# A change to a kernel

A Trainium2 kernel in Tile. Each change is traced through the code before it is run; then its result is given, and at the end why.

## The inputs

From the reference program:

~~~python
D_MODEL = 1024
BATCH = 1
SEQ = 1024
DEPTH = 2
GRID_W = 64
EPS = 1e-6
ROPE_THETA = 10000.0
Q_BLOCK = 128
MLA_HEADS = 6
MLA_NOPE = 64
MLA_ROPE = 32
MLA_V = 64
MLA_QK = MLA_NOPE + MLA_ROPE
Q_LORA = 256
KV_LORA = 128
MLA_WIDTH = MLA_HEADS * MLA_V
NA_HEADS = 6
NA_DIM = 64
NA_WIDTH = NA_HEADS * NA_DIM
NA_KR_MAX = 8
NA_KC = 16
DIFF_HEADS = 4
DIFF_QK = 32
DIFF_V = 2 * DIFF_QK
DIFF_WIDTH = DIFF_HEADS * DIFF_V
MIX_WIDTH = MLA_WIDTH + NA_WIDTH + DIFF_WIDTH
IN_SIZES = (Q_LORA, KV_LORA, MLA_ROPE, 3 * NA_WIDTH, 3 * DIFF_WIDTH, MLA_WIDTH, NA_WIDTH, DIFF_WIDTH)
N_IN = sum(IN_SIZES)
IN_SPLITS = tuple(sum(IN_SIZES[:i + 1]) for i in range(len(IN_SIZES) - 1))
kernel_name = "hybrid_mla_natten_diff_encoder"
_drawn_inputs = setup_inputs
def setup_inputs(seed: int = 0) -> dict:
    key = jax.random.key(seed)
    ks = jax.random.split(key, 24)
    f32 = jnp.float32
    L = DEPTH
    def nrm(k, shape, s):
        return jax.random.normal(k, shape, f32) * s
    def gain(k, shape):
        return 1.0 + 0.05 * jax.random.normal(k, shape, f32)
    return {
        "x": jax.random.normal(ks[0], (BATCH, SEQ, D_MODEL), f32),
        "c": jax.random.normal(ks[1], (BATCH, D_MODEL), f32),
        "ada_w": nrm(ks[2], (L, D_MODEL, 3 * D_MODEL), 0.5 * D_MODEL ** -0.5),
        "ada_b": nrm(ks[3], (L, 3 * D_MODEL), 0.02),
        "norm_g": gain(ks[4], (L, D_MODEL)),
        "w_in": nrm(ks[5], (L, D_MODEL, N_IN), D_MODEL ** -0.5),
        "q_lat_g": gain(ks[6], (L, Q_LORA)),
        "w_uq": nrm(ks[7], (L, Q_LORA, MLA_HEADS * MLA_QK), Q_LORA ** -0.5),
        "kv_lat_g": gain(ks[8], (L, KV_LORA)),
        "w_ukv": nrm(ks[9], (L, KV_LORA, MLA_HEADS * (MLA_NOPE + MLA_V)), KV_LORA ** -0.5),
        "mla_q_g": gain(ks[10], (L, MLA_QK)),
        "mla_k_g": gain(ks[11], (L, MLA_QK)),
        "na_q_g": gain(ks[12], (L, NA_DIM)),
        "na_k_g": gain(ks[13], (L, NA_DIM)),
        "na_rpb": nrm(ks[14], (L, NA_HEADS, 2 * NA_KR_MAX - 1, 2 * NA_KC - 1), 0.1),
        "diff_q_g": gain(ks[15], (L, DIFF_QK)),
        "diff_k_g": gain(ks[16], (L, DIFF_QK)),
        "lam_q1": nrm(ks[17], (L, DIFF_QK), 0.1),
        "lam_k1": nrm(ks[18], (L, DIFF_QK), 0.1),
        "lam_q2": nrm(ks[19], (L, DIFF_QK), 0.1),
        "lam_k2": nrm(ks[20], (L, DIFF_QK), 0.1),
        "subln_g": gain(ks[21], (L, DIFF_V)),
        "w_out": nrm(ks[22], (L, MIX_WIDTH, D_MODEL), MIX_WIDTH ** -0.5),
    }
def setup_inputs(seed=0):
    import zlib
    import numpy as np
    out = dict(_drawn_inputs(seed))
    spreads = {}
    factors = {'ada_b': 4.734,
     'norm_g': 7.898,
     'q_lat_g': 8.0,
     'w_uq': 4.107,
     'kv_lat_g': 8.0,
     'mla_q_g': 8.0,
     'mla_k_g': 8.0,
     'na_q_g': 8.0,
     'na_k_g': 8.0,
     'na_rpb': 8.0,
     'diff_q_g': 8.0,
     'diff_k_g': 8.0,
     'lam_q1': 8.0,
     'lam_k1': 8.0,
     'lam_q2': 8.0,
     'lam_k2': 8.0,
     'subln_g': 8.0}
    for name, (base, spread) in spreads.items():
        noise = np.random.default_rng([zlib.crc32(name.encode()), seed]).standard_normal(out[name].shape)
        drawn = base * np.exp(spread * noise) if base else spread * noise
        out[name] = __import__('jax').numpy.asarray(drawn.astype(out[name].dtype))
    for name, factor in factors.items():
        out[name] = (out[name] * factor).astype(out[name].dtype)
    return out
~~~

## The kernel

This version passes the check below. Parts that the changes do not touch are left out, as marked.

~~~python
import math
from contextlib import ExitStack
from functools import partial
import numpy as np
import concourse.bass as bass
import concourse.tile as tile
from concourse import mybir
from concourse.masks import make_identity
from concourse._compat import with_exitstack
F32 = mybir.dt.float32
F32R = mybir.dt.float32r
AF = mybir.ActivationFunctionType
ALU = mybir.AluOpType
AX = mybir.AxisListType
S = 1024
D = 1024
NT = 8
EPS = 1e-6
NEG = -1.0e30
N_IN = 3360
C_LAT, C_NA, C_DIFF, C_GATE = 0, 416, 1568, 2336
MLA_H, NA_H, DIFF_H = 6, 6, 4
OPT = dict(
    T=2,
    hl=(1, 3, 5, 7, 9, 11, 13, 15),
    na=dict(lead=4, tlead=6, ahead=3, delay=0.0, step=0.0),
    late=((0, 8, 0, 12, 4), (0, 0, 0, 8, 0)),
    next=dict(banks="FOFOFOFO", lo=(0, 1, 2, 3)),
    norms=(((0, 2), "V"), ((2, 2), "G")), ropes=((0, 2), (2, 2)), nas=(4, 5), vafter=2,
    gate=dict(plan=(6,) * 8 + (3, 2, 3, 3) * 34, turn=(2, 3, 4, 6), stage=(1, 2, 3, 4), defer=1, ev="A"),
    mla=dict(order="nkqKQ", lat="V", p=3, lead=6, setup=0.0, ahead=2, delay=0.0, step=0.0, fstep=0.0, vlag=0.0),
    wo=dict(lead=13.0, step=1.4, dve=()),
)
NA_CHUNKS = [(0, 2), (0, 3), (1, 3), (2, 3), (3, 3), (4, 3), (5, 3), (6, 2)]
@with_exitstack
def hybrid_encoder_kernel(
    ctx: ExitStack,
    tc: tile.TileContext,
    x: bass.AP,
    c: bass.AP,
    ada_w: bass.AP,
    ada_b: bass.AP,
    norm_g: bass.AP,
    w_in: bass.AP,
    q_lat_g: bass.AP,
    w_uq: bass.AP,
    kv_lat_g: bass.AP,
    w_ukv: bass.AP,
# ... lines 49 to 65 left out
    depth: int = 2,
    taps: dict | None = None,
):
    nc = tc.nc
    V, A, G, PE = nc.vector, nc.scalar, nc.gpsimd, nc.tensor
    taps = taps or {}
    A.preload_act_table_set("natural_log_exp_and_others")
    cp = ctx.enter_context(tc.tile_pool(name="cp", bufs=1))
    bp = ctx.enter_context(tc.tile_pool(name="bp", bufs=1))
    ps_s = ctx.enter_context(tc.tile_pool(name="ps_s", bufs=2, space=bass.MemoryType.PSUM))
    ps_1 = ctx.enter_context(tc.tile_pool(name="ps_1", bufs=2, space=bass.MemoryType.PSUM))
    dp = ctx.enter_context(tc.tile_pool(name="dp", bufs=1, space=bass.MemoryType.DRAM))
    xmid = dp.tile([S, D], F32, name="xmid")
    nk_d = dp.tile([128, 8, 384], F32, name="nk_d")
    v_d = dp.tile([8, 128, 6, 128], F32, name="v_d")
    wq_d = dp.tile([128, 3072], F32, name="wq_d")
    rpb_pk = dp.tile([depth * NA_H * 15 + 3, 31], F32, name="rpb_pk")
    rpb_rep = dp.tile([depth * NA_H, 129 * 512], F32, name="rpb_rep")
    count = [0]
    def T(pool, tag, shape, dt=F32, bufs=1):
        count[0] += 1
        return pool.tile(shape, dt, tag=tag, name=f"{tag}_{count[0]}", bufs=bufs)
    class Ring:
        def __init__(self, views):
            self.views, self.i = views, 0
        def __call__(self):
            self.i += 1
            return self.views[(self.i - 1) % len(self.views)]
    def pbig(dt=F32):
        return T(bp, "Pb", [128, 4096], dt)
    def cut(t, *spans):
        return Ring([t[:, a:b] for a, b in spans])
    def rawtile(shape, dt=F32):
        return T(bp, "raw", shape, dt, bufs=2)
    def psS():
        return T(ps_s, "S", [128, 1024], F32, bufs=2)
    def psT():
        return T(ps_1, "T", [128, 512], F32, bufs=OPT["T"])
    def psF():
        return T(ps_1, "F", [128, 512], F32, bufs=1) if OPT["T"] < 3 else psT()
    def psO():
        return T(ps_1, "O", [128, 512], F32, bufs=1)
    def f(ap):
        return ap.bitcast(F32)
    def tap(name, ap):
        if name in taps:
            nc.sync.dma_start(taps[name], ap)
    def copy_act(o, i, scale=1.0):
        A.activation(o, i, AF.Copy, scale=scale)
    ident = T(cp, "ident", [128, 128])
# ... lines 116 to 122 left out
    one = T(cp, "one", [128, 1])
# ... lines 124 to 126 left out
    def token_tiles(ap):
        return ap.rearrange("(r g c) d -> g r c d", g=8, c=8)
# ... lines 129 to 135 left out
    A.activation(ssb, csb, AF.Exp, scale=-1.0)
# ... lines 137 to 139 left out
    hT, hparts = [None, None], [None, None]
    def new_hT():
        for th in range(2):
            if th == 0:
                hparts[0] = [(0, T(bp, "R0", [128, 8, 2, 512], F32R), 8)]
            else:
                hparts[1] = [(4 * i, T(bp, f"R1{i}", [128, 4, 2, 512], F32R), 4) for i in range(2)]
            hT[th] = [t[:, k] for _, t, n in hparts[th] for k in range(n)]
    n1 = [T(bp, t, [128, 3, 1024]) for t in ("n1q", "n1k", "n1v")]
    x0 = [t[:, i] for t in n1 for i in range(3)]
    aux = x0.pop(2)
    stage = [T(bp, "nl", [128, 3328]), T(bp, "nd", [128, 6144])]
    wraw = [rawtile([128, 1024]) for _ in range(2)] + [T(cp, "t4", [128, 1024]), stage[0][:, 2048:3328]]
    wraw = [t[:, 0:832].rearrange("p (k n) -> p k n", k=2) for t in wraw]
    stage = [stage[0][:, i * 1024:(i + 1) * 1024] for i in range(2)] + [stage[1][:, i * 1024:(i + 1) * 1024] for i in range(6)]
# ... lines 155 to 160 left out
    vT = [T(cp, f"vT{l}", [128, 48]) for l in range(depth)]
    mod = [T(cp, f"mod{l}", [128, 24]) for l in range(depth)]
    AT = [T(cp, f"AT{l}", [128, 8]) for l in range(depth)]
    def vec_a(l):
        vr = T(cp, "t2", [128, 640])[0:32, 0:128]
        nc.sync.dma_start(vr[0:24], ada_b[l].rearrange("(a b) -> a b", b=128))
        nc.sync.dma_start(vr[24:32], norm_g[l].rearrange("(a b) -> a b", b=128))
        pv = psT()
        PE.transpose(pv[:, 0:32], vr, ident[0:32, 0:32])
        V.tensor_copy(vT[l][:, 0:32], pv[:, 0:32])
    def vec_b(l):
        vr = T(cp, "t2", [128, 640])[0:8, 0:128]
# ... lines 173 to 179 left out
        for r0, src in ((5, na_q_g), (6, na_k_g), (7, subln_g)):
            for e in range(2):
                nc.sync.dma_start(vr[r0:r0 + 1, e * 64:(e + 1) * 64], src[l:l + 1])
        pv = psO()
        PE.transpose(pv[:, 0:8], vr, ident[0:8, 0:8])
        t = vT[l]
        V.tensor_copy(t[:, 32:40], pv[:, 0:8])
        V.tensor_mul(t[:, 40:41], t[:, 37:38], t[:, 38:39])
# ... lines 188 to 193 left out
    def ada_src(l, j0, nb):
        return ada_w[l].rearrange("(p k) n -> p k n", k=8)[:, :, j0 * 128:(j0 + nb) * 128]
    def ada_scale(l, j=slice(0, 8)):
        V.scalar_tensor_tensor(AT[l][:, j], mod[l][:, 8:16][:, j], 1.0, vT[l][:, 24:32][:, j], ALU.add, ALU.mult)
    def ada_load(i):
        raws = [araw() for _ in range(2)]
        for b in range(2):
            nc.sync.dma_start(raws[b], ada_src(0, 2 * i + 8 * b, 2))
        return raws
    def ada_first(i, raws):
        pm = psO()
        for b in range(2):
            for k in range(2):
                for g in range(4):
                    PE.matmul(pm[g * 32:g * 32 + 32, b * 256:(b + 1) * 256], ssp[:, g * 2 + k], raws[b][:, g * 2 + k],
                              start=(k == 0), stop=(k == 1), skip_group_check=True)
        copy_act(arow, pm)
        pm = psO()
        for j in range(4):
            PE.matmul(pm[:, j:j + 1], arow[:, j * 128:(j + 1) * 128], one, start=True, stop=True)
        for b in range(2):
            js = slice(2 * i + 8 * b, 2 * i + 8 * b + 2)
            V.tensor_tensor(mod[0][:, js], pm[:, 2 * b:2 * b + 2], vT[0][:, js], ALU.add)
        ada_scale(0, slice(2 * i, 2 * i + 2))
    def ada_late(l, j, raw):
        src = ada_src(l, j, 1)
        acc = T(cp, "acc", [128, 128], bufs=2)
        for k in range(8):
            if k % 4 == 0:
                nc.sync.dma_start(raw[:, k:k + 4], src[:, k:k + 4])
            if k == 0:
                V.tensor_scalar(acc, raw[:, 0], ssb[:, 0:1], None, ALU.mult)
            else:
                V.scalar_tensor_tensor(acc, raw[:, k], ssb[:, k:k + 1], acc, ALU.mult, ALU.add)
        pm = psO()
        PE.matmul(pm[:, 0:1], acc, one, start=True, stop=True)
        V.tensor_tensor(mod[l][:, j:j + 1], pm[:, 0:1], vT[l][:, j:j + 1], ALU.add)
    def rstd_newton(dst, ss, n, width):
        w = T(cp, "t2", [128, 640])
        v, y, t = w[:, 0:width], w[:, 128:128 + width], w[:, 256:256 + width]
        V.tensor_scalar(v, ss, 1.0 / n, EPS, ALU.mult, ALU.add)
        A.activation(y, v, AF.Ln)
        A.activation(y, y, AF.Exp, scale=-0.5)
        V.tensor_tensor(t, y, y, ALU.mult)
        V.tensor_tensor(t, t, v, ALU.mult)
        V.tensor_scalar(t, t, -0.5, 1.5, ALU.mult, ALU.add)
        V.tensor_tensor(dst, y, t, ALU.mult)
    def rms_scale(st):
        V.tensor_scalar(st[:, 1:2], st[:, 0:1], 1.0 / D, EPS, ALU.mult, ALU.add)
        A.activation(st[:, 2:3], st[:, 1:2], AF.Ln)
        A.activation(st[:, 2:3], st[:, 2:3], AF.Exp, scale=-0.5)
        V.scalar_tensor_tensor(st[:, 3:4], st[:, 2:3], st[:, 1:2], st[:, 2:3], ALU.mult, ALU.mult)
        V.tensor_scalar(st[:, 3:4], st[:, 3:4], -0.5, 1.5, ALU.mult, ALU.add)
        V.tensor_tensor(st[:, 4:5], st[:, 2:3], st[:, 3:4], ALU.mult)
    def norm_tile(l, tt, xt, xr, hbuf):
        h = hbuf.rearrange("p (k n) -> p k n", k=8)
        st = T(cp, "st", [128, 8], bufs=2)
        A.activation(h, xt.rearrange("p (k n) -> p k n", k=8), AF.Square, accum_out=st[:, 0:1])
        rms_scale(st)
        V.tensor_scalar(xr, xt, st[:, 4:5], None, ALU.mult)
        for k0 in (0, 4):
            ps = psT().rearrange("p (k n) -> p k n", k=4)
            for k in range(4):
                PE.transpose(ps[:, k], xr[:, (k0 + k) * 128:(k0 + k + 1) * 128], ident)
            for k in range(4):
                j = k0 + k
                A.activation(h[:, j], ps[:, k], AF.Identity, bias=mod[l][:, j:j + 1], scale=AT[l][:, j:j + 1])
        th, tq = tt // 4, tt % 4
        for k0, t, n in hparts[th]:
# ... lines 263 to 265 left out
            V.tensor_tensor(lo, h[:, k0:k0 + n], f(hi), ALU.subtract)
    def load_block(l, kp, c0, n, piece, raw=None, o=512, loaded=False, act=False, lo=()):
        raw = rawtile([128, 2, 512]) if raw is None else raw
        pieces = []
        if not loaded:
            nc.sync.dma_start(raw[:, :, 0:n], w_rows(l, kp, c0, n))
        for kk in range(2):
            p = piece()
            if act:
                copy_act(p[:, 0:n], raw[:, kk, 0:n])
            else:
                V.tensor_copy(p[:, 0:n], raw[:, kk, 0:n])
            (V if 2 * kp + kk in lo else G).tensor_tensor(p[:, o:o + n], raw[:, kk, 0:n], f(p[:, 0:n]), ALU.subtract)
            pieces.append((p[:, 0:n], p[:, o:o + n]))
        return pieces
    def load_chunk(l, c0, n, piece, raws=(None,) * 4, loaded=(), **kw):
        pieces = []
        for kp in range(4):
            pieces += load_block(l, kp, c0, n, piece, raws[kp], loaded=kp in loaded, **kw)
        return pieces
    def w_rows(l, kp, c0, n):
        return w_in[l, kp * 256:(kp + 1) * 256, c0:c0 + n].rearrange("(k p) n -> p k n", p=128)
    vec_a(0)
    w_sg = T(bp, "sg", [128, 8, 1024], F32R)
    w_ring = Ring([w_sg[:, i] for i in range(8)])
    w_first = [[None] * 8]
    def start_rms(tt):
        st = T(cp, "st", [128, 8], bufs=2)
        A.activation(psS(), x0[tt], AF.Square, accum_out=st[:, 0:1])
        rms_scale(st)
        V.tensor_scalar(x0[tt], x0[tt], st[:, 4:5], 0.0, ALU.mult, ALU.add)
    def start_turn(th, k):
        ps = psF() if k % 3 == 2 else psT()
        for t in range(4):
            PE.transpose(ps[:, t * 128:(t + 1) * 128], x0[th * 4 + t][:, k * 128:(k + 1) * 128], ident)
        copy_act(stage[k].rearrange("p (g r c) -> p g r c", g=8, c=8)[:, :, th * 8:th * 8 + 8],
                 ps.rearrange("p (r g c) -> p g r c", g=8, c=8))
    def start_mod(th, k):
        h = stage[k][:, th * 512:(th + 1) * 512]
        A.activation(hT[th][k][:, 0], h, AF.Identity, bias=mod[0][:, k:k + 1], scale=AT[0][:, k:k + 1])
        A.activation(h, h, AF.Identity, bias=mod[0][:, k:k + 1], scale=AT[0][:, k:k + 1])
        (G if (th * 8 + k) in OPT['hl'] else V).tensor_tensor(hT[th][k][:, 1], h, f(hT[th][k][:, 0]), ALU.subtract)
    def start_project(k, tts):
        w = w_first[0]
        for tt in tts:
            hi, lo = (hT[tt // 4][k][:, i, tt % 4 * 128:(tt % 4 + 1) * 128] for i in range(2))
            PE.matmul(banks[tt], hi, w[k][0], start=(k == 0), stop=False)
            PE.matmul(banks[tt], hi, w[k][1], start=False, stop=False)
            PE.matmul(banks[tt], lo, w[k][0], start=False, stop=(k == 7))
    for tt in range(8):
        nc.sync.dma_start(x0[tt], x_n[tt])
        start_rms(tt)
        if tt % 4 == 3:
            for k in range(8):
                start_turn(tt // 4, k)
    for i in range(4):
        raws = ada_load(i)
        w_first[0][2 * i:2 * i + 2] = load_block(0, i, C_LAT, 416, w_ring, wraw[i], act=True)
        ada_first(i, raws)
        if i == 0:
            new_hT()
            banks = [psS(), psS()]
            banks = [s[:, a:a + 416] for s in banks for a in (0, 512)] + [b()[:, 0:416] for b in (psT, psT, psF)]
        for k in (2 * i, 2 * i + 1):
            for th in (1, 0):
                start_mod(th, k)
            start_project(k, (4, 5, 6, 0, 1, 2, 3))
    vec_b(0)
    banks.append(psO()[:, 0:416])
    for k in range(8):
        start_project(k, (7,))
    ropet = T(cp, "rope", [128, 8, 32])
    for t in range(8):
        src = rope[:, t].rearrange("(r g c) n -> r c g n", r=2, c=8)
        for r in range(2):
            nc.scalar.dma_start(ropet[t * 16 + r * 8:t * 16 + r * 8 + 8], src[r])
    cmask = T(cp, "cmask", [128, 24])
    rmask = T(cp, "rmask", [128, 16])
    def na_masks():
        rm = T(cp, "t2", [128, 640])[:, 0:32]
        cm = lambda o, *ap: bass.AP(tensor=colmask.tensor, offset=colmask.offset + o, ap=[list(i) for i in ap])
        nc.sync.dma_start(cmask, cm(8 * 64, (0, 16), (64, 8), (1, 24)))
        for half in range(2):
            nc.sync.dma_start(rm[half * 64:(half + 1) * 64], cm(half * (48 * 64 + 32), (128, 8), (0, 8), (1, 32)))
        G.tensor_copy(rmask, rm.rearrange("p (j two) -> p j two", two=2)[:, :, 0])
    def rpb_pack():
        for i in range(depth):
            nc.scalar.dma_start(rpb_pk[i * NA_H * 15:(i + 1) * NA_H * 15], na_rpb[i, :, :, 48:79].rearrange("h a b -> (h a) b"))
        nc.scalar.dma_start(rpb_pk[depth * NA_H * 15:], na_rpb[0, 0, 0:3, 48:79])
    def rpb_copies(i):
        base, pk = rpb_rep[i], rpb_pk[i * 15:i * 15 + 1]
        for c, n, run in ((0, 7, 513), (7, 1, 536)):
            dst = bass.AP(tensor=base.tensor, offset=base.offset + 513 * c, ap=[[8 * 512 + 31, 16], [513, n], [1, run]])
            src = bass.AP(tensor=pk.tensor, offset=pk.offset, ap=[[0, 16], [0, n], [1, run]])
            nc.scalar.dma_start(dst, src)
    late = [(0, j) for j in range(16, 24)] + [(1, j) for j in range(24) if depth > 1]
    late_raw, evicted = [None], [None]
    def late_step(n=1):
        for _ in range(n):
            if late:
                if late_raw[0] is None:
                    late_raw[0] = Ring([T(cp, "t4", [128, 8, 128])])
                if evicted[0] is None:
                    ada_late(*late.pop(0), late_raw[0]())
                else:
                    with tc.issue_after(evicted[0].ins):
                        ada_late(*late.pop(0), late_raw[0]())
    for l in range(depth):
        lam_init = 0.8 - 0.6 * math.exp(-0.3 * l)
# ... lines 375 to 379 left out
        piece = Ring([Wsg[:, i] for i in range(8)] + [Wpb[:, i] for i in range(4)])
        piece.i = 8 * len(w_first)
        gpiece = Ring([Wpb[:, i] for i in range(4)])
        def proj_chunk(c0, n, evict, side=None, piece=piece, o=512, steps=8, banks=()):
            pieces = w_first.pop() if w_first else load_chunk(l, c0, n, piece, o=o)
            for tt in range(8):
                th, tq = tt // 4, tt % 4
# ... lines 387 to 397 left out
        def sumsq(ps, n, dsts, there=False):
            sq = ps if there else T(cp, "t2", [128, 640])
            ins = A.activation(sq[:, 0:n], ps, AF.Square)
            for lo_, hi_, w, dst in dsts:
                V.tensor_reduce(dst, sq[:, lo_:hi_].rearrange("p (g w) -> p g w", w=w), AX.X, ALU.add)
            return ins
# ... lines 404 to 406 left out
        def ev_lat(tt, ps):
            evicted[0] = V.tensor_copy(nlat[:, tt], ps)
            sq = T(cp, "t2", [128, 640])
            for i, (a, b) in enumerate(((0, 256), (256, 384), (384, 416))):
                A.activation(sq[:, a:b], ps[:, a:b], AF.Square, accum_out=st_lat[:, i, tt:tt + 1])
        st_d = T(cp, "st_d", [128, 8, 16])
        def ev_dqk(tt, ps):
            evicted[0] = V.tensor_copy(nd[:, tt, 0:512], ps)
            ins = sumsq(ps, 512, [(0, 512, 32, st_d[:, tt])])
            if tt >= 2:
                with tc.issue_after(ins.ins):
                    rpb_copies(l * NA_H + tt - 2)
            elif tt == 0 and l == 0:
                with tc.issue_after(ins.ins):
                    rpb_pack()
# ... lines 422 to 431 left out
        for i, (a, b) in ((1, (256, 384)), (0, (0, 128)), (0, (128, 256))):
            src = nlat[:, :, a:b]
            G.tensor_tensor(src, src, rs_lat[:, i].unsqueeze(2).to_broadcast([128, 8, b - a]), ALU.mult)
        def rope_table(dst, gain, scale):
            cosb, sinb = ropet[:, :, 0:16], ropet[:, :, 16:32]
            for i, (tb, col, s) in enumerate(((cosb, 0, scale), (cosb, 16, scale), (sinb, 0, scale), (sinb, 16, -scale))):
                gcol = gain[:, col:col + 16].unsqueeze(1).to_broadcast([128, 8, 16])
                V.scalar_tensor_tensor(dst[:, :, i * 16:(i + 1) * 16], tb, s, gcol, ALU.mult, ALU.mult)
        def rope_apply(eng, dst, src, tb, tmp, shape):
            m = shape
            cb = tb[:, :, 0:32].unsqueeze(2).to_broadcast([128, 8, m, 32])
            sb = tb[:, :, 32:64].unsqueeze(2).to_broadcast([128, 8, m, 32])
            t1, t2 = tmp
            eng.tensor_tensor(t1, src, cb, ALU.mult)
            eng.tensor_tensor(t2, src, sb, ALU.mult)
            eng.tensor_tensor(dst[..., 0:16], t1[..., 0:16], t2[..., 16:32], ALU.add)
            eng.tensor_tensor(dst[..., 16:32], t1[..., 16:32], t2[..., 0:16], ALU.add)
# ... lines 449 to 462 left out
        def latent_t(kc):
            pt = psS()
            for t in range(8):
                PE.transpose(pt[:, t * 128:(t + 1) * 128], nlat[:, t, kc * 128:(kc + 1) * 128], ident)
            return pt
# ... lines 468 to 484 left out
        def k_norm():
            V.tensor_tensor(st_k, st_k, st_lat[:, 2].unsqueeze(2).to_broadcast([128, 8, 6]), ALU.add)
            rstd_newton(rs_k.rearrange("p a b -> p (a b)"), st_k.rearrange("p a b -> p (a b)"), 96, 48)
            nc.sync.dma_start(nk_d, nk_t)
# ... lines 489 to 507 left out
        def ev_dv(tt, ps):
            copy_act(nd[:, tt, 512:768], ps)
# ... lines 510 to 514 left out
        def rope_src(side, h0, n):
            return nd[:, :, side * 256 + h0 * 64:side * 256 + (h0 + n) * 64].rearrange("p t (m d) -> p t m d", d=32)
# ... lines 517 to 533 left out
        def chain(fn):
            if chained[0] is None:
                ins = fn()
            else:
                with tc.issue_after(chained[0]):
                    ins = fn()
            chained[0] = ins.ins
        obox = {}
        events = []
        def at(key, *fns):
            for fn in fns:
                events.append((key, len(events), fn))
        def run_events():
            for _, _, fn in sorted(events, key=lambda e: e[:2]):
                fn()
            events.clear()
        def transpose_plain(src_cols, dst, n, act):
            pt = psT()
            for i in range(n):
                ins = PE.transpose(pt[:, i * 128:(i + 1) * 128], src_cols(i), ident)
            pv = pt[:, 0:n * 128].rearrange("p (k n) -> p k n", n=128)
            if act:
                copy_act(dst, pv)
            else:
                V.tensor_copy(dst, pv)
            return ins
        def transpose_split(src_cols, hi4, lo4, n):
            pt = psT()
            for i in range(n):
                PE.transpose(pt[:, i * 128:(i + 1) * 128], src_cols(i), ident)
            pv = pt[:, 0:n * 128].rearrange("p (k n) -> p k n", n=128)
            copy_act(hi4, pv)
            V.tensor_tensor(lo4, pv, f(hi4), ALU.subtract)
# ... lines 567 to 586 left out
        def diff_form(h, i):
# ... lines 588 to 590 left out
            box = {}
            def stage():
                box["st"] = env["st"]()
                st = box["st"].rearrange("p (t a b d) -> p t a b d", t=8, a=2, b=2)
                s1 = src[:, :, m].unsqueeze(2).to_broadcast([128, 8, 2, 32])
                hi = st[:, :, 0] if side == 0 else st[:, :, :, 0]
                lo = st[:, :, 1] if side == 0 else st[:, :, :, 1]
                V.tensor_copy(hi, s1)
                G.tensor_tensor(lo, s1, f(hi), ALU.subtract)
            def turn(th):
                if th == 0:
                    env["f"][h, side, m] = env["fr"]()
                ps = psT()
                def pe():
                    for t in range(4):
                        c = (th * 4 + t) * 128
                        ins = PE.transpose(ps.bitcast(F32R)[:, t * 128:(t + 1) * 128], box["st"][:, c:c + 128], identr)
                    return ins
                chain(pe)
                copy_act(env["f"][h, side, m][:, th * 512:(th + 1) * 512], ps)
                env["turned"] += th
            return stage, turn
        class DiffItem:
            def __init__(self, i):
                self.h, self.qt = i // 8, i % 8
                self.o = slice(64 * (i % 2), 64 * (i % 2) + 64)
                self.stt = T(cp, "sm", [128, 8], bufs=8)
            def scores(self, m):
                h, stt = self.h, self.stt
                q, k = env["f"][h, 0, m], env["f"][h, 1, m]
                ps = psS()
                def pe():
                    for a in range(2):
                        ins = PE.matmul(ps[:, a * 512:(a + 1) * 512], q[:, self.qt * 128:(self.qt + 1) * 128],
                                        k[:, a * 512:(a + 1) * 512], start=True, stop=True)
                    return ins
                chain(pe)
                V.tensor_reduce(stt[:, m:m + 1], ps, AX.X, ALU.max, negate=True)
                p = env["p1"][h] if m else env["p0"][h]()
                A.activation(p, ps.rearrange("p (k n) -> p k n", k=8), AF.Exp, bias=stt[:, m:m + 1],
                             accum_out=stt[:, 2 + m:3 + m])
                V.reciprocal(stt[:, 4 + m:5 + m], stt[:, 2 + m:3 + m])
                if m == 0:
                    G.tensor_scalar(p, p, stt[:, 4:5], 0.0, ALU.mult, ALU.add)
                    self.p = p
                else:
                    V.tensor_tensor(stt[:, 5:6], stt[:, 5:6], env["nlam"], ALU.mult)
                    V.scalar_tensor_tensor(self.p, p, stt[:, 5:6], self.p, ALU.mult, ALU.add)
            def turn(self):
                self.pt = env["pt"]()
                for kh in range(2):
                    ps = psT()
                    def pe():
                        for i in range(4):
                            ins = PE.transpose(ps[:, i * 128:(i + 1) * 128], self.p[:, kh * 4 + i], ident)
                        return ins
                    chain(pe)
                    copy_act(self.pt[:, kh * 4:kh * 4 + 4], ps.rearrange("p (k n) -> p k n", n=128))
        def diff_values(pair):
            v = nd[:, :, 512 + pair[0].h * 64:576 + pair[0].h * 64]
            qs = slice(pair[0].qt // 2 * 128, (pair[0].qt // 2 + 1) * 128)
            def pe():
                for k in range(8):
                    for it in pair:
                        ins = PE.matmul(env["O"][it.o, qs], v[:, k], it.pt[:, k], start=(k == 0), stop=(k == 7),
                                        skip_group_check=True)
                return ins
            chain(pe)
        def diff_norm(h):
            A.activation(env["tmp"][0], env["O"], AF.Square)
        def diff_norm2(h):
            y, O, e = env["tmp"][0], env["O"], h % 2
            own, other = slice(64 * e, 64 * e + 64), slice(64 - 64 * e, 128 - 64 * e)
            pss = psT()
            chain(lambda: PE.matmul(pss, blk, y, start=True, stop=True))
            A.activation(y, pss, AF.Ln, bias=epst, scale=1.0 / 64)
            A.activation(y, y, AF.Exp, scale=-0.5)
            V.tensor_tensor(y[own], O[own], y[own], ALU.mult)
            z = T(cp, "t2", [128, 640])[:, 0:512]
            V.tensor_tensor(z[own], O[other], y[other], ALU.mult)
            g = sg[own, 6 + h // 2].rearrange("p (t two n) -> p two t n", two=2, n=128)
            for half, w in ((e, y), (1 - e, z)):
                G.tensor_tensor(g[:, half], g[:, half], w[own].rearrange("p (t n) -> p t n", n=128), ALU.mult)
        sg = T(bp, "sg", [128, 8, 1024])
        gw = {}
        def gate_weights(j):
            raw = env["raw"].rearrange("p (k n) -> p k n", k=8)
            c0 = C_GATE + j * 128
            nc.sync.dma_start(raw, w_in[l, :, c0:c0 + 128].rearrange("(k p) n -> p k n", p=128))
            gw[j] = []
            for half in range(2):
                w = gpiece().rearrange("p (l k n) -> p l k n", l=2, k=4)
                V.tensor_copy(w[:, 0], raw[:, half * 4:half * 4 + 4])
                G.tensor_tensor(w[:, 1], raw[:, half * 4:half * 4 + 4], f(w[:, 0]), ALU.subtract)
                gw[j].append(w)
        def gate_unit(j, th):
# ... lines 687 to 706 left out
            else:
                G.tensor_tensor(g, g, w, ALU.mult)
            yield True
        def gate_stream(order):
            gate_weights(order[0])
            for i, j in enumerate(order):
                if i + 1 < len(order):
                    gate_weights(order[i + 1])
                else:
                    while env["turned"] < 4 * DIFF_H:
                        yield True
                    nq_weights()
                for th in range(2):
# ... lines 720 to 722 left out
        def gates(n):
            due[0] += n
            if due[1]:
                due[1] -= 1
                return
            while due[0] > 0:
                due[0] -= 1
                end = next(stream, stream)
                if end is stream or end:
                    due[1] = OPT["gate"]["defer"] - 1
                    return
        st_n = T(cp, "st_d", [128, 8, 16])[:, 0:6].rearrange("p a b -> p (a b)").rearrange("p (a b) -> p a b", b=12)
        rs_n = T(cp, "rs_d", [128, 8, 16])[:, 0:6].rearrange("p a b -> p (a b)").rearrange("p (a b) -> p a b", b=12)
        n1 = {}
        def nq_weights():
            n1["q"] = T(bp, "n1q", [128, 8, 384])
            raws = n1["q"].rearrange("p t n -> p (t n)").rearrange("p (i k n) -> p i k n", k=2, n=256)
            places = [t[:, i * 512:(i + 1) * 512] for t in env["st"].views for i in range(2)]
            places += [Wp[:, i * 512:(i + 1) * 512] for i in range(4)]
            n1["w"] = load_chunk(l, C_NA, 256, Ring(places), [raws[:, i] for i in range(4)], o=256)
        def nq_unit(tt):
            th, ts_ = tt // 4, slice(tt % 4 * 128, (tt % 4 + 1) * 128)
            ps = (psT if env["done"] else psF)()[:, 0:256]
            for k in range(8):
                for i, (a, b) in enumerate(((0, 0), (0, 1), (1, 0))):
                    chain(partial(PE.matmul, ps, hT[th][k][:, a, ts_], n1["w"][k][b], start=(k == 0 and i == 0),
                                  stop=(k == 7 and i == 2)))
                    if (k, i) != (7, 2):
                        yield
            V.tensor_copy(n1["q"][:, tt, 0:256], ps)
            sumsq(n1["q"][:, tt, 0:256], 256, [(0, 256, 64, st_n[:, tt, 0:4])])
            yield True
        env, due = diff_setup(), [0, 0]
        stream = gate_stream((6, 7, 0, 1, 2, 3, 4, 5))
        items = [DiffItem(i) for i in range(8 * DIFF_H)]
        forms_of = [[diff_form(h, i) for i in range(4)] for h in range(DIFF_H)]
        plan = list(OPT["gate"]["plan"])
        for i in range(4):
            stage, turn = forms_of[0][i]
            stage()
            gates(plan.pop(0))
            turn(0)
            gates(plan.pop(0))
            turn(1)
        n = len(items)
        for i in range(-1, n + 1):
            q, nxt = i % 8, forms_of[i // 8 + 1] if 0 <= i < 8 * DIFF_H - 8 else None
            if i + 1 < n:
                items[i + 1].scores(0)
            gates(plan.pop(0))
            if i + 1 < n:
                items[i + 1].scores(1)
            gates(plan.pop(0))
            if i > 1 and i % 2 == 0:
                diff_values(items[i - 2:i])
            gates(plan.pop(0))
            if nxt and q in OPT["gate"]["stage"]:
                nxt[OPT["gate"]["stage"].index(q)][0]()
            if 0 <= i < n:
                items[i].turn()
            gates(plan.pop(0))
            if nxt and q in OPT["gate"]["turn"]:
                for th in range(2):
                    nxt[OPT["gate"]["turn"].index(q)][1](th)
            if i > 0 and i % 8 == 0:
                diff_norm(i // 8 - 1)
            if i > 1 and i % 8 == 1:
                diff_norm2(i // 8 - 1)
        gates(16)
        diff_norm2(DIFF_H - 1)
        env["done"] = True
        while next(stream, stream) is not stream:
            pass
        tap(f"sg_{l}", sg)
        if l == 0:
            na_masks()
        Wnd = T(bp, "nd", [128, 6, 1024], F32R)
        nq, nk, nv = n1["q"], T(bp, "n1k", [128, 8, 384]), T(bp, "n1v", [128, 8, 384])
        def ev_nqk(tt, ps):
            evicted[0] = V.tensor_copy(nq[:, tt, 256:384], ps[:, 0:128])
            V.tensor_copy(nk[:, tt], ps[:, 128:512])
            sumsq(ps, 512, [(0, 512, 64, st_n[:, tt, 4:12])])
        def ev_nv(tt, ps):
            copy_act(nv[:, tt], ps)
        if late:
            late_raw[0] = Ring([T(cp, "t4", [128, 8, 128]), nl[:, 2048:3072].rearrange("p (k n) -> p k n", k=8)])
        wide = [Wnd[:, i] for i in range(6)] + [Wpb[:, 2 + i] for i in range(2)]
        proj_chunk(C_NA + 256, 512, ev_nqk, piece=Ring(wide), steps=OPT["late"][l][3])
        evicted[0] = None
        rstd_newton(rs_n.rearrange("p a b -> p (a b)"), st_n.rearrange("p a b -> p (a b)"), 64, 96)
# ... lines 813 to 815 left out
        def na_table(h):
            t = rawtile([128, 768]) if h % 2 else T(cp, "t4", [128, 768])
            tr, te, ti = (t[:, i:i + 384] for i in (0, 384, 0))
            base = rpb_rep[l * NA_H + h]
            src = bass.AP(tensor=base.tensor, offset=base.offset + 7 * 31 + 7, ap=[[512, 128], [31, 16], [1, 24]])
            nc.sync.dma_start(tr.rearrange("p (j y) -> p j y", y=24), src)
            te, ti = (v.rearrange("p (d j x) -> p d j x", d=3, x=8) for v in (te, ti))
            for d in range(3):
                G.tensor_tensor(te[:, d], tr.rearrange("p (j y) -> p j y", y=24)[:, :, d * 8:d * 8 + 8],
                                rmask.unsqueeze(2).to_broadcast([128, 16, 8]), ALU.add)
            G.tensor_tensor(ti, te, cmask.rearrange("p (d x) -> p d x", x=8).unsqueeze(2).to_broadcast([128, 3, 16, 8]), ALU.add)
            return t[:, 384:768], t[:, 0:384]
        def na_forms(h, part=(0, 1)):
            e = h % 2
            hs = slice(h * 64, (h + 1) * 64)
            m, o = (64, 0) if e else (0, 64)
            gq = vT[l][m:m + 64, 40:41]
            q, khi, klo = (forms[:, 3 * e + i] for i in range(3))
            ps_ = slice((h // 2) * 128, (h // 2 + 1) * 128)
            for th in range(2 if 0 in part else 0):
                ns = slice(th * 512, (th + 1) * 512)
                ps = psF()
                for t in range(4):
                    PE.transpose(ps[:, t * 128:(t + 1) * 128], nq[:, th * 4 + t, ps_], ident)
                A.activation(q[m:m + 64, ns], ps[m:m + 64], AF.Copy, scale=gq)
                V.scalar_tensor_tensor(q[o:o + 64, ns], ps[m:m + 64], gq, f(q[m:m + 64, ns]), ALU.mult, ALU.subtract)
            if 1 not in part:
# ... lines 843 to 848 left out
            for th in range(2):
                ns = slice(th * 512, (th + 1) * 512)
                ps = psF()
                for t in range(4):
                    PE.transpose(ps[:, t * 128:(t + 1) * 128], kn[:, th * 4 + t].rearrange("p h d -> p (h d)"), ident)
                copy_act(khi[:, ns], ps)
                V.tensor_tensor(klo[:, ns], ps, f(khi[:, ns]), ALU.subtract)
        def na_item(h, p):
# ... lines 857 to 878 left out
            def second():
                pb = box["p"]
                qs = slice(tq * 128, (tq + 1) * 128)
                transpose_plain(lambda i: pb[:, i * 128:(i + 1) * 128], PTf[qb][:, 0:n, qs], n, True)
            def third():
                if p == 1:
                    obox["na", h] = psO()
                O = obox["na", h][:, p // 2 * 128:(p // 2 + 1) * 128]
                for i in range(3):
                    for t in (p - 1, p):
                        c, m = NA_CHUNKS[t]
                        if i < m:
                            PE.matmul(O[t % 2 * 64:t % 2 * 64 + 64], nv[:, c + i, h * 64:(h + 1) * 64],
                                      PTf[qb][:, i, t % 4 * 128:(t % 4 + 1) * 128], start=(i == 0), stop=(i == m - 1),
                                      skip_group_check=True)
            def finish():
                m = 64 * e
                g = sg[m:m + 64, 3 + h // 2].rearrange("p (t two n) -> p two t n", two=2, n=128)
                for half in range(2):
                    O = obox["na", h][half * 64:half * 64 + 64].rearrange("p (t n) -> p t n", n=128)
                    V.tensor_tensor(g[:, half], g[:, half], O, ALU.mult)
            return first, second, ([third] if p % 2 else []) + ([finish] if p == 7 else [])
        def nv_side(tt):
            nonlocal forms
            if tt == OPT["nas"][0]:
                forms = T(bp, "R0", [128, 8, 1024], F32R)
                na_forms(0, (0,))
            if tt == OPT["nas"][1]:
                na_forms(0, (1,))
# ... lines 908 to 950 left out
        def mla_v(h):
            with ExitStack() as after:
                if h < 2:
                    after.enter_context(tc.issue_after(na_late[0].ins))
                nc.gpsimd.dma_start(mla[f"v{h % 2}"], v_d[:, :, h].rearrange("t p d -> p t d"))
# ... lines 956 to 984 left out
        def mla_kn(h):
            kst = mla["kst"]()
            mla["k", h] = kst
            rk = rs_k[:, :, h:h + 1]
            G.tensor_tensor(kst[:, :, 0:64], mla["nk"][:, :, h * 64:(h + 1) * 64], rk.to_broadcast([128, 8, 64]), ALU.mult)
            G.tensor_tensor(kst[:, :, 64:128].rearrange("p t (a d) -> p t a d", a=2),
                            kper.unsqueeze(2).to_broadcast([128, 8, 2, 32]),
                            rk.unsqueeze(3).to_broadcast([128, 8, 2, 32]), ALU.mult)
        def mla_kt(h, th):
            e = h % 2
            ps = psF()
            for t in range(4):
                PE.transpose(ps[:, t * 128:(t + 1) * 128], mla["k", h][:, th * 4 + t], ident)
            hi, lo = (forms[:, (6, 4)[e] + i, th * 512:(th + 1) * 512] for i in range(2))
            copy_act(hi, ps)
            V.tensor_tensor(lo, ps, f(hi), ALU.subtract)
        def mla_item(h, qt):
# ... lines 1002 to 1006 left out
            def first():
                ps = psS()
                for a in range(2):
                    o, ks = ps[:, a * 512:(a + 1) * 512], slice(a * 512, (a + 1) * 512)
                    PE.matmul(o, qhi[:, ts_], khi[:, ks], start=True, stop=False)
                    PE.matmul(o, qhi[:, ts_], klo[:, ks], start=False, stop=False)
                    PE.matmul(o, qlo[:, ts_], khi[:, ks], start=False, stop=True)
                stt = T(cp, "sm", [128, 8], bufs=8)
                rs = mla["rs_q"][:, h, qt:qt + 1]
                V.tensor_reduce(stt[:, 0:1], ps, AX.X, ALU.max, negate=True)
                V.tensor_tensor(stt[:, 3:4], stt[:, 0:1], rs, ALU.mult)
                p = att_p()
                A.activation(p, ps, AF.Exp, bias=stt[:, 3:4], scale=rs, accum_out=stt[:, 1:2])
                V.reciprocal(stt[:, 2:3], stt[:, 1:2])
                mla["g"] = G.tensor_scalar(p, p, stt[:, 2:3], 0.0, ALU.mult, ALU.add)
                box["p"] = p
            def second():
                if "PT" not in mla:
                    mla["PT"] = {}
                if b not in mla["PT"]:
                    mla["PT"][b] = T(bp, f"R1{b}", [128, 2, 8, 256], F32R)
                PT = mla["PT"][b]
                for kh in range(2):
                    ks = slice(kh * 4, kh * 4 + 4)
                    transpose_split(lambda i: box["p"][:, (kh * 4 + i) * 128:(kh * 4 + i + 1) * 128],
                                    PT[:, 0, ks, qs], PT[:, 1, ks, qs], 4)
            def pv(k):
                if k == 0:
                    box["o"] = psO()[:, 0:256]
                for hl in range(2):
                    PE.matmul(box["o"], mla[f"v{e}"][:, k], mla["PT"][b][:, hl, k], start=(k == 0 and hl == 0), stop=(k == 7 and hl == 1))
            def finish():
                O = box["o"]
                u = T(cp, "t2", [128, 640])[:, 0:256]
                m, o = (64, 0) if e else (0, 64)
                copy_act(u[m:m + 64], O[o:o + 64])
                V.tensor_tensor(u[m:m + 64], O[m:m + 64], u[m:m + 64], ALU.add)
                g = sg[m:m + 64, h // 2, (qt // 2) * 256:(qt // 2 + 1) * 256]
                (V if h == MLA_H - 1 and qt == 7 else G).tensor_tensor(g, g, u[m:m + 64], ALU.mult)
            return first, second, ([partial(pv, k) for k in range(8)] + [finish] if qt % 2 else [])
        wo = {}
        wo_t = {}
        def load_wo(i):
            if i == 0:
                t = T(bp, "n1v", [128, 3, 1024], F32R)
                wo_t["s"] = [t[:, j] for j in range(3)] + mla["free"]
                wo_t["x"] = mla["x"]
            if i == 5:
                t = T(bp, "nl", [128, 3, 1024], F32R)
                wo_t["s"] += [t[:, j] for j in range(3)] + [T(cp, "t4", [128, 1024], F32R)] + mla["free_v"]
            k, raw, (hi, lo) = (4, 5, 6, 7, 3, 0, 1, 2)[i], wo_t["x"][:, i % 2], wo_t["s"][2 * i:2 * i + 2]
            nc.sync.dma_start(raw, w_out[l, k * 128:(k + 1) * 128])
            V.tensor_copy(hi, raw)
            (V if i in OPT["wo"]["dve"] else G).tensor_tensor(lo, raw, f(hi), ALU.subtract)
            wo[k] = (hi, lo)
        def make_gb():
            gb = wo_t["x"][:, 2]
            dg = rawtile([128, 1024])
            ones, dg = dg[:, 0:128], dg[:, 128:1024].rearrange("p (a n) -> p a n", n=128)
            with tc.issue_after(mla["g"].ins):
                G.memset(ones, 1.0)
            for hf in range(2):
                ps = psF()
                for j in range(4):
                    d = dg[:, hf * 3 + j % 4]
                    G.tensor_scalar(d, ident, mod[l][:, 16 + hf * 4 + j:17 + hf * 4 + j], 0.0, ALU.mult, ALU.add)
                    PE.matmul(ps[:, j * 128:(j + 1) * 128], ones, d, start=True, stop=True)
                copy_act(gb[:, hf * 512:(hf + 1) * 512], ps)
        na_tabs, na_late = {}, [None]
        pos = 0
        def h_na(h, p, o):
            def table():
                na_tabs[h] = na_table(h)
            at(p - o["tlead"], table)
            if h:
                at(p - o["lead"], lambda: na_forms(h))
        def h_mla(h, p, o):
            if h == 0:
                at(p - o["lead"] + o["setup"], mla_setup)
            fns = {"n": partial(mla_kn, h), "q": partial(mla_q, h, 0), "k": partial(mla_kt, h, 0), "Q": partial(mla_q, h, 1),
                   "K": partial(mla_kt, h, 1)}
            fns = [fns[i] for i in o["order"]]
            for i, fn in enumerate(fns):
                at(p - o["lead"] + i * o["fstep"], fn)
            at(p + o["vlag"], partial(mla_v, h))
        for kind, heads, make, hook in (("na", NA_H, na_item, h_na),
                                        ("mla", MLA_H, mla_item, h_mla)):
            o = OPT[kind]
            for h in range(heads):
                hook(h, pos, o)
                for qt in range(8):
                    first, second, third = make(h, qt)
                    start = pos - o["ahead"]
                    at(start, first)
                    at(pos + 0.5, second)
                    for i, fn in enumerate(third):
                        at(pos + 0.6 + o["delay"] + (i + 1) * o["step"], fn)
                    pos += 1
        for i in range(7):
            at(pos - OPT["wo"]["lead"] + i * OPT["wo"]["step"], partial(load_wo, i))
        at(pos - 4, make_gb)
        run_events()
        load_wo(7)
        tap(f"mix_{l}", sg)
        gb = wo_t["x"][:, 2]
        ring1 = cut(pbig(), (0, 1024), (1024, 2048), (2048, 3072), (3072, 4096))
        if l + 1 < depth:
            ada_scale(l + 1)
            new_hT()
            w_raw = [wo_t["x"][:, i].rearrange("p (k n) -> p k n", k=2) for i in range(2)] + [None] * 2
            for kp in range(2):
                nc.sync.dma_start(w_raw[kp][:, :, 0:416], w_rows(l + 1, kp, C_LAT, 416))
        for tt in range(8):
            xt = ring1()
            nc.sync.dma_start(xt, x_t[tt] if l == 0 else xm_t[tt])
            ps = psS()
            for half in (1, 0):
                mx = rawtile([128, 2, 4, 128], F32R)
                src = sg[:, half * 4:half * 4 + 4, tt * 128:(tt + 1) * 128]
                V.tensor_copy(mx[:, 0], src)
                G.tensor_tensor(mx[:, 1], src, f(mx[:, 0]), ALU.subtract)
                for k in (3, 0, 1, 2):
                    w = wo[half * 4 + k]
                    first, last = half == 1 and k == 3, half == 0 and k == 2
                    for n in range(2):
                        o, ns = ps[:, n * 512:(n + 1) * 512], slice(n * 512, (n + 1) * 512)
# ... lines 1133 to 1143 left out
        if l + 1 < depth:
            w_sg = T(bp, "sg", [128, 8, 1024], F32R)
            w_first = [load_chunk(l + 1, C_LAT, 416, Ring([w_sg[:, i] for i in range(8)]), w_raw, loaded=range(2), lo=OPT["next"]["lo"])]
_INS = ["x", "c", "ada_w", "ada_b", "norm_g", "w_in", "q_lat_g", "w_uq", "kv_lat_g", "w_ukv", "mla_q_g", "mla_k_g",
        "na_q_g", "na_k_g", "na_rpb", "diff_q_g", "diff_k_g", "lam_q1", "lam_k1", "lam_q2", "lam_k2", "subln_g",
        "w_out"]
def constants():
    inv = np.float32(10000.0) ** (-np.arange(0, 32, 2, dtype=np.float32) / np.float32(32))
    ang = np.arange(S, dtype=np.float32)[:, None] * inv.astype(np.float32)[None, :]
    t = np.concatenate([np.cos(ang), np.sin(ang)], axis=1).astype(np.float32)
    rope = np.ascontiguousarray(t.reshape(8, 128, 32).transpose(1, 0, 2))
    cq, ck = np.arange(64)[:, None], np.arange(64)[None, :]
    start = np.clip(cq - 8, 0, 48)
    m = np.where((ck >= start) & (ck < start + 16), 0.0, NEG).astype(np.float32)
    cs, sn = np.cos(ang).T.astype(np.float32), np.sin(ang).T.astype(np.float32)
    ropeq = np.ascontiguousarray(np.concatenate([np.ones((64, S), np.float32), cs, cs, -sn, sn], axis=0))
    return rope, ropeq, np.ascontiguousarray(np.concatenate([m, m], axis=0))
def host_arrays(inputs):
    arrays = {}
    for name in _INS:
        a = np.asarray(inputs[name])
        if name == "x":
            a = a[0]
        if name == "na_rpb":
            a = np.pad(a, ((0, 0), (0, 0), (0, 0), (48, 48)))
        arrays[name] = np.ascontiguousarray(a)
    arrays["rope_t"], arrays["ropeq"], arrays["colmask"] = constants()
    return arrays
def kernel(**inputs):
# ... lines 1173 to 1176 left out
    for name, a in host_arrays(inputs).items():
        arrays[f"in_{name}_dram"] = a
        args.append(nc.dram_tensor(f"in_{name}_dram", a.shape, F32, kind="ExternalInput").ap())
    args.append(nc.dram_tensor("out_0_dram", (S, D), F32, kind="ExternalOutput").ap())
# ... lines 1181 to 1185 left out
~~~

## The check

Each version is built for the chip and then run in the instruction-level simulator with its race detector on. The run must end, and the outputs must be finite and agree with the reference within bounds. A version can fail by a data race, a semaphore race, a deadlock, NaN or inf, wrong values, a read of memory that it has not written, or a refusal by the build. The simulator fills memory that was never written with NaN and refuses most reads of bytes that still belong to an earlier tile. Tile gives a tile its slot at its first write; tiles of one tag take their slots in the order in which the code first writes them, while other ready work may be reordered; a deadlock over slots is found when the kernel is built. The race detector takes semaphore waits and drains, with what follows from them, as order. Queue order serves between TensorE's matmuls and transposes, except in the row-tile case below; on another engine it does not order a compute instruction's write after an earlier compute instruction's read, whatever the distance. It also counts as data races, when nothing orders them, two engines on one PSUM bank and 32-partition quadrant, reads included; two matmuls from different row tiles of one tiling mode into one bank and quadrant; and two Pool instructions in which different Q7 cores both read or both write the same 16 partitions, the cores being counted from each operand's start partition. A wait on an engine's compute instruction covers its earlier compute instructions. Most reads of SBUF or PSUM bytes last written under another tensor's name are refused, padding included.

## Change 1, to the kernel above

~~~diff
--- before.py
+++ after.py
@@ -27,7 +27,7 @@
     late=((0, 8, 0, 12, 4), (0, 0, 0, 8, 0)),
     next=dict(banks="FOFOFOFO", lo=(0, 1, 2, 3)),
     norms=(((0, 2), "V"), ((2, 2), "G")), ropes=((0, 2), (2, 2)), nas=(4, 5), vafter=2,
-    gate=dict(plan=(6,) * 8 + (3, 2, 3, 3) * 34, turn=(2, 3, 4, 6), stage=(1, 2, 3, 4), defer=1, ev="A"),
+    gate=dict(plan=(6,) * 8 + (3, 2, 3, 3) * 34, turn=(2, 3, 4, 6), stage=(1, 2, 3, 5), defer=1, ev="A"),
     mla=dict(order="nkqKQ", lat="V", p=3, lead=6, setup=0.0, ahead=2, delay=0.0, step=0.0, fstep=0.0, vlag=0.0),
     wo=dict(lead=13.0, step=1.4, dve=()),
 )
@@ -225,9 +225,15 @@
                 V.tensor_scalar(acc, raw[:, 0], ssb[:, 0:1], None, ALU.mult)
             else:
                 V.scalar_tensor_tensor(acc, raw[:, k], ssb[:, k:k + 1], acc, ALU.mult, ALU.add)
-        pm = psO()
-        PE.matmul(pm[:, 0:1], acc, one, start=True, stop=True)
-        V.tensor_tensor(mod[l][:, j:j + 1], pm[:, 0:1], vT[l][:, j:j + 1], ALU.add)
+        late_end()
+        late_acc.append((l, j, acc))
+    late_acc = []
+    def late_end():
+        if late_acc:
+            l, j, acc = late_acc.pop()
+            pm = psO()
+            PE.matmul(pm[:, 0:1], acc, one, start=True, stop=True)
+            V.tensor_tensor(mod[l][:, j:j + 1], pm[:, 0:1], vT[l][:, j:j + 1], ALU.add)
     def rstd_newton(dst, ss, n, width):
         w = T(cp, "t2", [128, 640])
         v, y, t = w[:, 0:width], w[:, 128:128 + width], w[:, 256:256 + width]
@@ -291,7 +297,10 @@
     w_first = [[None] * 8]
     def start_rms(tt):
         st = T(cp, "st", [128, 8], bufs=2)
-        A.activation(psS(), x0[tt], AF.Square, accum_out=st[:, 0:1])
+        if tt % 2:
+            V.tensor_tensor_reduce(psS(), x0[tt], x0[tt], 1.0, 0.0, ALU.mult, ALU.add, st[:, 0:1])
+        else:
+            A.activation(psS(), x0[tt], AF.Square, accum_out=st[:, 0:1])
         rms_scale(st)
         V.tensor_scalar(x0[tt], x0[tt], st[:, 4:5], 0.0, ALU.mult, ALU.add)
     def start_turn(th, k):
@@ -302,8 +311,8 @@
                  ps.rearrange("p (r g c) -> p g r c", g=8, c=8))
     def start_mod(th, k):
         h = stage[k][:, th * 512:(th + 1) * 512]
-        A.activation(hT[th][k][:, 0], h, AF.Identity, bias=mod[0][:, k:k + 1], scale=AT[0][:, k:k + 1])
-        A.activation(h, h, AF.Identity, bias=mod[0][:, k:k + 1], scale=AT[0][:, k:k + 1])
+        V.tensor_scalar(h, h, AT[0][:, k:k + 1], mod[0][:, k:k + 1], ALU.mult, ALU.add)
+        copy_act(hT[th][k][:, 0], h)
         (G if (th * 8 + k) in OPT['hl'] else V).tensor_tensor(hT[th][k][:, 1], h, f(hT[th][k][:, 0]), ALU.subtract)
     def start_project(k, tts):
         w = w_first[0]
@@ -320,7 +329,7 @@
                 start_turn(tt // 4, k)
     for i in range(4):
         raws = ada_load(i)
-        w_first[0][2 * i:2 * i + 2] = load_block(0, i, C_LAT, 416, w_ring, wraw[i], act=True)
+        w_first[0][2 * i:2 * i + 2] = load_block(0, i, C_LAT, 416, w_ring, wraw[i])
         ada_first(i, raws)
         if i == 0:
             new_hT()
@@ -770,24 +779,24 @@
             if i + 1 < n:
                 items[i + 1].scores(0)
             gates(plan.pop(0))
+            if nxt and q in OPT["gate"]["stage"]:
+                nxt[OPT["gate"]["stage"].index(q)][0]()
+            if i > 1 and q == 1:
+                diff_norm2(i // 8 - 1)
             if i + 1 < n:
                 items[i + 1].scores(1)
             gates(plan.pop(0))
             if i > 1 and i % 2 == 0:
                 diff_values(items[i - 2:i])
+                if q == 0:
+                    diff_norm(i // 8 - 1)
             gates(plan.pop(0))
-            if nxt and q in OPT["gate"]["stage"]:
-                nxt[OPT["gate"]["stage"].index(q)][0]()
             if 0 <= i < n:
                 items[i].turn()
             gates(plan.pop(0))
             if nxt and q in OPT["gate"]["turn"]:
                 for th in range(2):
                     nxt[OPT["gate"]["turn"].index(q)][1](th)
-            if i > 0 and i % 8 == 0:
-                diff_norm(i // 8 - 1)
-            if i > 1 and i % 8 == 1:
-                diff_norm2(i // 8 - 1)
         gates(16)
         diff_norm2(DIFF_H - 1)
         env["done"] = True
@@ -1111,6 +1120,7 @@
         gb = wo_t["x"][:, 2]
         ring1 = cut(pbig(), (0, 1024), (1024, 2048), (2048, 3072), (3072, 4096))
         if l + 1 < depth:
+            late_end()
             ada_scale(l + 1)
             new_hT()
             w_raw = [wo_t["x"][:, i].rearrange("p (k n) -> p k n", k=2) for i in range(2)] + [None] * 2
~~~

### Trace

1. Hunks in order.
- H1: `stage` becomes (1, 2, 3, 5); `turn` stays (2, 3, 4, 6). Touches `env["st"]` ring views and `env["fr"]` forms.
- H2: `ada_late` defers its matmul and `mod` write to `late_end`; tags `acc` (bufs=2) and `O` (bufs=1), `mod[l]`.
- H3: odd `tt` in `start_rms` uses `V.tensor_tensor_reduce` into `psS()` and `st[:, 0:1]`.
- H4: `start_mod` modulates `h` in place on V, then ACT copies to the F32R `hT`.
- H5: the first `load_block` drops `act=True`; V writes `w_sg` pieces from `wraw`.
- H6: in the diff loop, staging, `diff_norm` and `diff_norm2` move earlier in the trip; `env["O"]`, `env["tmp"][0]`, tags `T`, `t2`.
- H7: `late_end()` before `ada_scale(l + 1)`.

2. H2, count of late steps. `late` holds (0,16)..(0,23) and (1,0)..(1,23): 8 + 24 = 32 entries. `late[0]` in OPT is (0, 8, 0, 12, 4), sum 24. The remainder is `late[1]` = (0, 0, 0, 8, 0), sum 8, and 24 + 8 = 32. So layer 0 consumes (0,16)..(0,23) and (1,0)..(1,15); layer 1 consumes (1,16)..(1,23) in `proj_chunk(C_NA + 256, ..., steps=OPT["late"][l][3])`. The calls of `late_step` inside proj_chunk are left out; the counts above come from printed constants, and the printed `if late:` before `late_raw[0] = Ring(...)` fits entries remaining in layer 1.

3. H2, trips by hand. Call 1, (0,16): `late_end()` finds an empty list, appends (0,16). Call 2, (0,17): fills acc slot 1, ends (0,16) from slot 0, appends (0,17). Call 3, (0,18): allocates acc in slot 0; its earlier tile was last read by the matmul issued in call 2. Two acc tiles are live at most, which bufs=2 covers. Call 9, (1,0): ends (0,23), so `mod[0][:, 23]` is written within layer 0 before `make_gb`. Call 24, (1,15): stays pending until H7.

4. H7. At l = 0, `late_end()` pops (1,15) and writes `mod[1][:, 15:16]` before `ada_scale(1)` reads `mod[1][:, 8:16]`. That closes the scale columns. The `psO()` tile here follows the last MLA `box["o"]`, whose reader `finish` was issued in `run_events()`, so the single O slot is free in code order.

5. H2 in the last layer. Calls 25 to 32 handle (1,16)..(1,23). Call 25 finds the list empty after H7. Call 32 ends (1,22) and appends (1,23). Who pops it? `late_end` is called only from `ada_late` and from H7. `late` is now empty, so `late_step` skips `ada_late` through `if late:`. H7 sits under `if l + 1 < depth:`, which for l = 1, depth = 2 is false. The diff adds no other call, and the left-out lines cannot call a name that the diff introduces. The line `V.tensor_tensor(mod[l][:, j:j + 1], pm[:, 0:1], vT[l][:, j:j + 1], ALU.add)` never runs for l = 1, j = 23.

6. Reader of that column. `make_gb` runs `G.tensor_scalar(d, ident, mod[l][:, 16 + hf * 4 + j:17 + hf * 4 + j], 0.0, ALU.mult, ALU.add)`. For hf = 0, j = 0 it reads column 16; for hf = 1, j = 3 it reads column 23. `mod[1]` is `T(cp, "mod1", [128, 24])` with its own tag, and its only printed writer is the deferred line (`ada_first` writes `mod[0]` alone). Column 23, 4 bytes on each of 128 partitions, is thus read without a write. These bytes are either never written or carry another name; the second is refused as a read. If the read returns the NaN fill, `d` becomes NaN, the ones-matmul spreads it to `gb[:, 896:1024]`, and it reaches the last 128 output columns. This occurs on every schedule that reaches layer 1's `make_gb`.

7. H3. Two SBUF inputs are the same `x0[tt]`, so both start in quadrant 0 and the hang condition of the Trainium skill, "VectorE: DVE Perf Modes", is not met. The output is an fp32 PSUM write, a 4-byte dtype, spanning the two banks of a fresh S tile; even trips use ACT on another S tile, and live tiles have disjoint banks. The argument order and acceptance of `tensor_tensor_reduce` by the builder are not printed, and the Trainium skill does not say; a refusal remains possible. Value: sum of x·x, equal to the Square accumulation.

8. H4. `h * AT + mod` equals the earlier `scale * in + bias`. Both pointer scalars are fp32 on partition 0. `mod[0][:, k]` and `AT[0][:, k]` for k = 2i, 2i+1 are written by `ada_first(i, raws)` earlier in the same trip. `hi` is now the F32R copy of the modulated `h`, and `lo = h - f(hi)` follows it, so hi + lo equals h. Tile tracks V write, ACT read, and V or G read on `stage[k]`.

9. H5. `V.tensor_copy(p[:, 0:n], raw[:, kk, 0:n])` reads SBUF `wraw[i]`, [128, 2, 416], and writes SBUF F32R; legal for V. The G subtraction reads what V wrote, a tracked dependency.

10. H6 with H1, stage ring. Order for head h+1: stage0 at q=1, stage1 at q=2 early, turn0 at q=2 end, stage2 at q=3 early, turn1 at q=3 end, turn2 at q=4 end, stage3 at q=5, turn3 at q=6. Does a stage overwrite a view before its turn? Before the change stage2 at q=3 also preceded turn1, and followed turn0, so at most two views were live. After: at stage2, view 0 is turned, view 1 live; at stage3, both earlier are turned. Two views suffice, and `nq_weights` with eight places (two per view plus four) implies two views. Turn positions are unchanged, so the form ring sees the same sequence. diff_setup is left out.

11. H6, norms. `diff_norm(i // 8 - 1)` at i = 8, 16, 24, 32 now directly follows `diff_values(items[i-2:i])`, the last pair of the head, so O is complete. `diff_norm2` at i = 9, 17, 25 runs before `scores(1)`, after the Square at i−1 and before `diff_values` at i+1 rewrites O. At i = −1, q = 7, nothing fires; the loop ends at i = 32, and the final `diff_norm2(3)` follows. One suspicion: `env["tmp"][0]` now holds the squares across `items[i].turn()`, and the scaled y across `scores(1)`; whether `tmp` aliases `p1` or `pt` lies in the left-out diff_setup and is not decided here. Four `plan.pop` calls per trip remain, 34 trips, 136 + 8 entries.

12. Weighing. The certain fault is the pending (1,23) entry that is never flushed, leaving `mod[1][:, 23]` unwritten when `make_gb` reads it in layer 1. A builder refusal of H3 or aliasing in H6 would come earlier but is only possible. The forecast is a failure at that read, most likely reported as a read of unwritten memory, with NaN in the output as the close alternative.

Verdict before the run: it reads memory that it has not written, or goes out of bounds (chance of passing: 4 in 100).

### Result

The version read memory that it had not written, or went out of bounds.

~~~text
RuntimeError: Attempt to read data for sbuf tensor mod1_21_113 (id: 26) accessed memory that's uninitialized
~~~

## Trying a fix

Steps 5 and 6 found it: the message's `mod1_21_113` is `mod[1]`, whose column 23 waits in `late_acc` when layer 1's `make_gb` reads it. The message gives no column. A repair must flush before both `make_gb` loops; its head also serves layer 0, and `O` is free there.

~~~diff
--- before.py
+++ after.py
@@ -1070,4 +1070,5 @@
             wo[k] = (hi, lo)
         def make_gb():
+            late_end()
             gb = wo_t["x"][:, 2]
             dg = rawtile([128, 1024])
~~~

In layer 1 the new call writes column 23 before `make_gb` reads it. In layer 0 it ends (1,15) earlier, and the later flush finds an empty list. At `pos - 4`, item 91's `finish` has been traced and item 93's `pv(0)` has not, so the one `O` slot takes the extra tile in order. The two `acc` slots suffice. A race from the moved norms or staging, possibly hidden by the first fault, is the main remaining risk; a pass is likely. Chance of passing: 87 in 100.

The patched version passed the check.

The pass confirms that the flush cures the fault; the patched version was not run on a chip. The change stays whole, but its later `late_end()` now finds an empty list, and no run tested a hunk alone. "must flush before both `make_gb` loops" is too strong: only the read at hf = 1, j = 3 needs it. A call right after `proj_chunk(C_NA + 256, ...)` would likely serve too.

## Why change 1 failed

The rule comes from the code: a value whose write is deferred to the next call needs a flush of its own when no next call comes, issued before the first reader. In the original kernel `ada_late` wrote its column within the same call, which protected this read.

A chip would be harmed too (not run): leftover SBUF bytes would fill `gb[:, 896:1024]` in the last layer.

The trace in hindsight. The forecast was right. Step 5 decided it; step 6 found the reader.

Step 11 is false in "the scaled y across `scores(1)`": every read of `y` is issued inside `diff_norm2`, before `scores(1)`.

Steps 2 to 5 rested on left-out `proj_chunk` lines for the 24 + 8 split. Step 10 inferred two views of `env["st"]` without `diff_setup`.

Both further doubts concern lines the patched version keeps. The builder accepts `tensor_tensor_reduce` (step 7), and the suspected aliasing of `env["tmp"][0]` (step 11) does not fail the check. The simulator refused the read instead of returning NaN, which settles the alternative in steps 6 and 12.

To carry over. When a change defers the tail of a step to the next call, follow the last entry of the list: check that a flush is issued before the first reader on every trip of the outer loop, including the last one, where a guard such as `if l + 1 < depth:` is false.
